# A change to a kernel

A Trainium2 kernel in Tile for eight cores. Each change is traced through the code before it is run; then its result is given, and at the end why.

## The inputs

From the reference program:

~~~python
D_MODEL = 1024
BATCH = 1
SEQ = 1024
DEPTH = 1
HEAD_DIM = 64
N_FOX_HEADS = 8
N_SB_HEADS = 8
FOX_WIDTH = N_FOX_HEADS * HEAD_DIM
SB_WIDTH = N_SB_HEADS * HEAD_DIM
MIX_WIDTH = FOX_WIDTH + SB_WIDTH
IN_COLS = 3 * FOX_WIDTH + 3 * SB_WIDTH + N_FOX_HEADS
Q_BLOCK = 128
N_MEM = 256
N_MEM_HEADS = 4
MEM_HEAD_DIM = D_MODEL // N_MEM_HEADS
D_FF = ((8 * D_MODEL // 3 + 255) // 256) * 256
CONV_WIDTH = 3
EPS = 1e-6
kernel_name = "hybrid_fox_stickbreak_memxattn_convffn"
_drawn_inputs = setup_float32
def setup_float32(seed: int = 0) -> dict:
    key = jax.random.key(0)
    ks = jax.random.split(key, 24)
    f32 = jnp.float32
    def nrm(k, shape, fan_in):
        return jax.random.normal(k, shape, f32) * (fan_in ** -0.5)
    def gain(k, shape):
        return 1.0 + 0.02 * jax.random.normal(k, shape, f32)
    return {
        "x": jax.random.normal(ks[0], (BATCH, SEQ, D_MODEL), f32),
        "mem": jax.random.normal(ks[1], (BATCH, N_MEM, D_MODEL), f32),
        "attn_norm_g": gain(ks[2], (DEPTH, D_MODEL)),
        "w_in": nrm(ks[3], (DEPTH, D_MODEL, IN_COLS), D_MODEL),
        "b_forget": jnp.linspace(1.0, 6.0, N_FOX_HEADS, dtype=f32)[None, :]
                    + 0.1 * jax.random.normal(ks[4], (DEPTH, N_FOX_HEADS), f32),
        "fox_out_g": gain(ks[5], (DEPTH, FOX_WIDTH)),
        "sb_out_g": gain(ks[6], (DEPTH, SB_WIDTH)),
        "w_out": nrm(ks[7], (DEPTH, MIX_WIDTH, D_MODEL), MIX_WIDTH),
        "xattn_norm_g": gain(ks[8], (DEPTH, D_MODEL)),
        "mem_norm_g": gain(ks[9], (DEPTH, D_MODEL)),
        "w_mq": nrm(ks[10], (DEPTH, D_MODEL, D_MODEL), D_MODEL),
        "w_mkv": nrm(ks[11], (DEPTH, D_MODEL, 2 * D_MODEL), D_MODEL),
        "w_mo": nrm(ks[12], (DEPTH, D_MODEL, D_MODEL), D_MODEL),
        "ffn_norm_g": gain(ks[13], (DEPTH, D_MODEL)),
        "w_up": nrm(ks[14], (DEPTH, D_MODEL, 2 * D_FF), D_MODEL),
        "conv_w": nrm(ks[15], (DEPTH, CONV_WIDTH, 2 * D_FF), CONV_WIDTH),
        "conv_b": 0.02 * jax.random.normal(ks[16], (DEPTH, 2 * D_FF), f32),
        "w_down": nrm(ks[17], (DEPTH, D_FF, D_MODEL), D_FF),
        "final_norm_g": gain(ks[18], (D_MODEL,)),
    }
def setup_float32(seed=0):
    import zlib
    import numpy as np
    out = dict(_drawn_inputs(seed))
    spreads = {}
    factors = {'attn_norm_g': 2.669,
     'fox_out_g': 5.226,
     'sb_out_g': 5.088,
     'xattn_norm_g': 8.0,
     'mem_norm_g': 8.0,
     'ffn_norm_g': 4.772,
     'conv_b': 4.984,
     'final_norm_g': 2.903}
    for name, (base, spread) in spreads.items():
        noise = np.random.default_rng([zlib.crc32(name.encode()), seed]).standard_normal(out[name].shape)
        drawn = base * np.exp(spread * noise) if base else spread * noise
        out[name] = __import__('jax').numpy.asarray(drawn.astype(out[name].dtype))
    for name, factor in factors.items():
        out[name] = (out[name] * factor).astype(out[name].dtype)
    return out
def setup_inputs():
    return {k: jnp.asarray(v).astype(jnp.bfloat16) for k, v in setup_float32(0).items()}
~~~

## The kernel

This version passes the check below. Parts that the changes do not touch are left out, as marked.

~~~python
import numpy as np
import concourse.bass as bass
import concourse.tile as tile
from concourse import mybir
BF = mybir.dt.bfloat16
F32 = mybir.dt.float32
F16 = mybir.dt.float16
ACT = mybir.ActivationFunctionType
ALU = mybir.AluOpType
AX = mybir.AxisListType
RG = [list(range(8))]
EPS = 1e-6
NEG = -1.0e30
D = 1024
NF = 44
EIGHT = ("core_a", "core_b", "hbm")
HEAD = ("core_a", "core_b")
def input_shard_spec():
    return {
        "b_forget": (None, EIGHT),
        "mem": (None, "hbm", None),
        "w_mq": (None, None, HEAD),
        "w_mo": (None, HEAD, None),
    }
def kernel(tc, ins, outs):
# ... lines 26 to 42 left out
    with top:
        cst = top.enter_context(tc.tile_pool(name="cst", bufs=1))
        sml = top.enter_context(tc.tile_pool(name="sml", bufs=1))
        big = top.enter_context(tc.tile_pool(name="big", bufs=1))
        K = 1024
        WUP_AT = [0, 8, 16, 24, 48, 32, 40, 61, 69]
        WDN_AT = [77, 81, 85, 89, 93, 97, 101, 105, 109, 113, 117]
        gp = nc.gpsimd
        SYNC, NOSYNC = mybir.DependencyClass.Sync, mybir.DependencyClass.NoSync
        def after(inst, others, cls=NOSYNC):
            for o in others:
                tc.add_manual_dep(inst.ins, o.ins.name, mybir.DependencyInfo(cls, mybir.DependencyReason.DATA))
            return inst
        table = {"load": None, "used": []}
        def tables(name):
            ld = nc.scalar.preload_act_table_set(name)
            after(ld, table["used"] + ([table["load"]] if table["load"] else []))
            table["load"], table["used"] = ld, []
        def act(*a, **k):
            i_ = after(nc.scalar.activation(*a, **k), [table["load"]])
            table["used"].append(i_)
            return i_
        tables("sigmoid_and_others")
        bulk = []
        def bulk_load(**k):
            i_ = nc.sync.dma_start(**k)
            if len(bulk) >= 3:
                after(i_, [bulk[-3]], SYNC)
            bulk.append(i_)
        P1 = [[1, 128]]
        def const(name, dt, shape=(128, 128), pool=cst):
            return pool.tile(list(shape), dt, name=name)
        onesh = const("onesh", F16)
        gp.memset(onesh[:], 1.0)
        jh = const("jh", F16)
        gp.affine_select(out=jh[:], in_=onesh[:], pattern=P1, compare_op=ALU.is_equal, fill=0.0,
                         base=-127, channel_multiplier=1)
        identh = const("identh", F16)
        gp.affine_select(out=identh[:], in_=onesh[:], pattern=P1, compare_op=ALU.is_equal, fill=0.0,
                         base=0, channel_multiplier=-1)
        mhalf = const("mhalf", F32, (128, 1))
        nc.vector.memset(mhalf[:], -0.5)
        xown = sml.tile([128, D], BF, name="xown")
        xoT = sml.tile([128, 8, 128], BF, name="xoT")
        presb = sml.tile([128, 128], F32, name="presb")
        wout = big.tile([128, 8, D], BF, name="wout", offset=81 * K)
        a_all = big.tile([128, 8, 8, 128], F16, name="a_all", offset=97 * K)
        b_all = big.tile([128, 8, D], F16, name="b_all", offset=113 * K)
        oT = sml.tile([128, 8, 128], F16, name="oT")
        oTr = sml.tile([128, 8, 128], F16, name="oTr")
        gT = cst.tile([128, 84], F32, name="gT")
        cwT = cst.tile([128, 132], F32, name="cwT")
        gfin = cst.tile([128, D], BF, name="gfin")
        ab = ExitStack()
        pa = ab.enter_context(tc.tile_pool(name="pa", bufs=1))
        wk = ab.enter_context(tc.tile_pool(name="wk", bufs=2))
        psA = ab.enter_context(tc.tile_pool(name="psA", bufs=1, space=bass.MemoryType.PSUM))
        sel8 = pa.tile([8, 8, 128], F32, name="sel8")
        Es = []
        for n in range(2):
            E = pa.tile([128, D + 1], F32, name=f"E{n}")
            nc.vector.memset(E[:, 0:1], 1.0)
            Es.append(E)
        def tr_ps():
            return psA.tile([128, 8, 128], F16, name="trp", tag="tr", bufs=1)
        def mm_ps():
            return psA.tile([128, 512], F32, name="mmp", tag="mm", bufs=3)
        def s_ps():
            return psA.tile([128, D], F32, name="sp", tag="s", bufs=2)
        xs = big.tile([128, 8, D], BF, name="xs", offset=16 * K)
        xT = big.tile([128, 8, D], F16, name="xT", offset=32 * K)
        wi = big.tile([128, 8, 385], BF, name="wi", offset=48 * K)
        ncb = big.tile([128, D], F32, name="ncb", offset=56 * K + 512)
        g0 = pa.tile([8, 128], BF, name="g0")
        g1 = pa.tile([76, 128], BF, name="g1")
        g2 = pa.tile([88, 128], BF, name="g2")
        g3 = pa.tile([44, 128], BF, name="g3")
        def rows(ap):
            return ap.flatten().rearrange("(a b) -> a b", b=128)
        def load_x(t):
            nc.sync.dma_start(out=xs[:, t, :], in_=x[t * 128:(t + 1) * 128, :])
        def load_wi(slot, j):
            nc.sync.dma_start(out=wi[:, :, slot * 64:slot * 64 + 64],
                              in_=w_in[:, bass.ds(pid * 64 + 512 * j, 64)].rearrange("(k p) c -> p k c", p=128))
        nc.scalar.dma_start(out=g0[:], in_=rows(ins["attn_norm_g"][:, :]))
        bfg = sml.tile([128, 1], BF, name="bfg")
        nc.scalar.dma_start(out=bfg[:], in_=ins["b_forget"][:, :].broadcast_to([128, 1]))
        for t in range(4):
            load_x(t)
        for slot, j in ((0, 0), (1, 3), (2, 1), (3, 4)):
            load_wi(slot, j)
        for t in range(4, 8):
            load_x(t)
        load_wi(4, 5)
        load_wi(5, 2)
        nc.sync.dma_start(out=wi[:, :, 384:385], in_=w_in[:, bass.ds(pid + 3072, 1)].rearrange("(k p) c -> p k c", p=128))
        ms = pa.tile([128, D], BF, name="ms")
        wq = big.tile([128, 8, 256], BF, name="wq", offset=61 * K)
        wkv = big.tile([128, 8, 2, 256], BF, name="wkv", offset=65 * K)
        wo = big.tile([128, 2, D], BF, name="wo", offset=73 * K)
# ... lines 143 to 162 left out
        def load_up(c, pool):
            t_ = pool.tile([128, 8, 2, 256], BF, name=f"wup{c}", **({"offset": WUP_AT[c] * K} if c < 9 else {}))
            for g in range(2):
                bulk_load(out=t_[:, :, g, :],
                          in_=w_up[:, g * 2816 + c * 256:g * 2816 + c * 256 + 256].rearrange("(k p) c -> p k c", p=128))
            wup[c] = t_
        for c in range(2):
            load_up(c, big)
        gps = mm_ps()
        nc.tensor.matmul(gps[:, 0:8], g0[:], identh[0:8, 0:8], start=True, stop=True)
        g_attn = cst.tile([128, 8], F32, name="g_attn")
        nc.vector.tensor_scalar_mul(g_attn[:], gps[:, 0:8], 1.0 / 32)
        gab = g_attn[:].unsqueeze(2).to_broadcast([128, 8, 128])
        junk = wk.tile([128, D], BF, name="junk", tag="junk", bufs=1)
        rx = sml.tile([128, 8], F32, name="rx")
        def rstd32(src, name, dst):
            ss = sml.tile([128, 1], F32, name=name + "_s")
            se = sml.tile([128, 1], F32, name=name + "_e")
            nc.scalar.activation(junk[:], src, ACT.Square, scale=1.0 / 1024, accum_out=ss[:])
            nc.vector.tensor_scalar_add(se[:], ss[:], EPS / 1024)
            gp.tensor_tensor(dst, se[:], mhalf[:], ALU.pow)
        def x_tile(t):
            i = 7 - t
            r = rx[:, t:t + 1]
            rstd32(xs[:, t, :], f"x{t}", r)
            jr = wk.tile([128, 128], F16, name="jr", tag="jr", bufs=3)
            nc.vector.tensor_scalar_mul(jr[:], jh[:], r)
            tp = s_ps()
            for k in range(8):
                nc.tensor.matmul(tp[:, k * 128:(k + 1) * 128], xs[:, t, k * 128:(k + 1) * 128], jr[:], start=True, stop=True)
            nc.vector.tensor_tensor(xT[:, :, i * 128:(i + 1) * 128], tp[:].rearrange("p (k q) -> p k q", k=8), gab, ALU.mult)
        qT = pa.tile([128, D], F16, name="qT")
        kT = pa.tile([128, D], F16, name="kT")
        vv = pa.tile([128, 8, 129], F16, name="vv")
        nc.vector.memset(vv[:, :, 128:129], 1.0)
        bf32 = sml.tile([128, 1], F32, name="bf32")
        nc.vector.tensor_copy(bf32[:], bfg[:])
        tt = sml.tile([128, 8], F32, name="tt")
        def qk(half_, j):
            sl = slice(half_ * 512, half_ * 512 + 512)
            ps = mm_ps()
            for k in range(8):
                nc.tensor.matmul(ps[:], wi[:, k, j * 128:(j + 1) * 128], xT[:, k, sl], start=(k == 0), stop=(k == 7))
            if j == 0:
                nc.scalar.mul(qT[:, sl], ps[:], 0.125)
            else:
                nc.vector.tensor_copy(kT[:, sl], ps[:])
        def vproj(i):
            ps = mm_ps()
            for k in range(8):
                nc.tensor.matmul(ps[:, 0:129], xT[:, k, i * 128:(i + 1) * 128], wi[:, k, 256:385], start=(k == 0), stop=(k == 7))
            nc.scalar.activation(tt[:, 7 - i:8 - i], ps[:, 128:129], ACT.Identity, bias=bf32[:])
            nc.scalar.copy(vv[:, i, 0:128], ps[:, 0:128])
        negc = sml.tile([128, 8], F32, name="negc")
        def gates():
            ab_ = sml.tile([128, 8], F32, name="ab_")
            ex = sml.tile([128, 8], F32, name="ex")
            ln = sml.tile([128, 8], F32, name="ln")
            mn = sml.tile([128, 8], F32, name="mn")
            nlf = sml.tile([128, 8], F32, name="nlf")
            nc.scalar.activation(ab_[:], tt[:], ACT.Abs)
            act(ex[:], ab_[:], ACT.Exp, scale=-1.0)
            act(ln[:], ex[:], ACT.Ln, bias=1.0)
            gp.tensor_scalar_min(mn[:], tt[:], 0.0)
            gp.tensor_tensor(nlf[:], ln[:], mn[:], ALU.subtract)
            cps = mm_ps()
            nc.tensor.matmul(cps[:, 0:8], cumt[:], nlf[:], start=True, stop=False, skip_group_check=True)
            for t in range(7):
                nc.tensor.matmul(cps[:, t + 1:8], onesf[:], nlf[:, t:t + 1].to_broadcast([128, 7 - t]), start=False,
                                 stop=(t == 6), skip_group_check=True)
            nc.scalar.copy(negc[:], cps[:, 0:8])
            rps = mm_ps()
            nc.tensor.matmul(rps[0:8, 0:128], negc[:], identf[:], start=True, stop=True)
            crow = sml.tile([8, 128], F32, name="crow")
            nc.scalar.copy(crow[:], rps[0:8, 0:128])
            for h_ in (1, 0):
                bps = mm_ps()
                for q_ in range(4):
                    nc.tensor.matmul(bps[:, q_ * 128:(q_ + 1) * 128], sel8[:, 7 - (h_ * 4 + q_), :], crow[:], start=True, stop=True)
                nc.scalar.copy(ncb[:, h_ * 512:h_ * 512 + 512], bps[:])
        osb = pa.tile([128, 8, 128], F16, name="osb")
        def scores(i, lo, mask):
            n = D - i * 128
            zp = s_ps()
            for a in range(0, n, 512):
                e = min(n, a + 512)
                nc.tensor.matmul(zp[:, a:e], qT[lo:lo + 64, i * 128:(i + 1) * 128], kT[lo:lo + 64, i * 128 + a:i * 128 + e],
                                 start=True, stop=(a > 0), skip_group_check=True)
            nc.tensor.matmul(zp[:, 0:128], identh[:], mask[:], start=False, stop=True, skip_group_check=True)
            return zp, n
        keeps = {}
        KEEP_AT = {0: 16, 1: 20, 2: 24, 3: 27.5}
        def sb_keep(i):
            zp, n = scores(i, 64, mqks)
            if i in KEEP_AT:
                keep = big.tile([128, n], F32, name=f"keep{i}", offset=int(KEEP_AT[i] * K))
            else:
                keep = pa.tile([128, n], F32, name=f"keep{i}")
            act(keep[:], zp[:, 0:n], ACT.Sigmoid, scale=-1.0)
            keeps[i] = keep
        sas = {}
        def sb_scan(i):
            n = D - i * 128
            E = Es[i % 2]
            nc.vector.tensor_tensor_scan(E[:, 1:n + 1], keeps[i][:], keeps[i][:], 1.0, ALU.mult, ALU.bypass)
            a_ = wk.tile([128, D], F16, name="a_", tag="a_")
            gp.tensor_tensor(a_[:, 0:n], E[:, 0:n], E[:, 1:n + 1], ALU.subtract)
            sas[i] = a_
        def sb_pv(i):
            nb = 8 - i
            a_ = sas[i]
            tp = tr_ps()
            for j in range(nb):
                nc.tensor.transpose(tp[:, j, :], a_[:, j * 128:(j + 1) * 128], identh[:])
            aT = wk.tile([128, 8, 128], F16, name="aT", tag="aT")
            nc.scalar.copy(aT[:, 0:nb, :], tp[:, 0:nb, :])
            op = mm_ps()
            for j in range(nb):
                nc.tensor.matmul(op[:, 0:64], aT[:, j, :], vv[:, i + j, 0:64], start=(j == 0), stop=(j == nb - 1))
            nc.scalar.copy(osb[:, i, 64:128], op[:, 0:64])
        mx = sml.tile([128, 8], F32, name="mx")
        dm = pa.tile([128, 8, 128], BF, name="dm")
        def fox_max(i):
            sp, n = scores(i, 0, mqk)
            jk = wk.tile([128, D], BF, name="jk", tag="junk", bufs=1)
            nc.vector.tensor_tensor_reduce(jk[:, 0:n], sp[:, 0:n], ncb[:, i * 128:D], 1.0, -3.0e38, ALU.add, ALU.max,
                                           mx[:, i:i + 1])
            nc.vector.tensor_scalar(dm[:, i, :], identh[:], mx[:, i:i + 1], -1.0, ALU.mult, ALU.mult)
        def fox_half(half_):
            base = half_ * 4
            pts = {}
            for j in range(7, base - 1, -1):
                nq = min(4, j - base + 1)
                sp = mm_ps()
                nc.tensor.matmul(sp[:, 0:nq * 128], kT[0:64, j * 128:(j + 1) * 128],
                                 qT[0:64, base * 128:(base + nq) * 128], start=True, stop=False, skip_group_check=True)
                nc.tensor.matmul(sp[:, 0:nq * 128], onesb[:], dm[:, base:base + nq, :], start=False,
                                 stop=(j - base >= 4), skip_group_check=True)
                if j - base < 4:
                    q_ = j - base
                    nc.tensor.matmul(sp[:, q_ * 128:(q_ + 1) * 128], identh[:], mkq[:], start=False, stop=True,
                                     skip_group_check=True)
                pt = wk.tile([128, 512], F16, name="pt", tag="pt", bufs=8)
                act(pt[:, 0:nq * 128], sp[:, 0:nq * 128], ACT.Exp, bias=negc[:, 7 - j:8 - j])
                pts[j] = pt
            for q_ in range(4):
                i = base + q_
                op = mm_ps()
                for j in range(i, 8):
                    nc.tensor.matmul(op[:, 0:65], pts[j][:, q_ * 128:(q_ + 1) * 128], vv[:, j, 64:129],
                                     start=(j == i), stop=(j == 7))
                rd = wk.tile([128, 1], F32, name="rd", tag="rd")
                nc.vector.reciprocal(rd[:], op[:, 64:65])
                nc.scalar.activation(osb[:, i, 0:64], op[:, 0:64], ACT.Copy, scale=rd[:])
        def gains():
            gps = mm_ps()
            nc.tensor.matmul(gps[:, 0:76], g1[:], identh[0:76, 0:76], start=True, stop=True)
            nc.tensor.matmul(gps[:, 128:216], g2[:], identh[0:88, 0:88], start=True, stop=True)
            nc.tensor.matmul(gps[:, 256:300], g3[:], identh[0:44, 0:44], start=True, stop=True)
            nc.scalar.copy(gT[:, 8:84], gps[:, 0:76])
            nc.scalar.copy(cwT[:, 0:88], gps[:, 128:216])
            nc.scalar.copy(cwT[:, 88:132], gps[:, 256:300])
        g_x, g_mem, g_ffn, g_o = (gT[:, 8 * i:8 * i + 8] for i in range(1, 5))
        cbT = gT[:, 40:84]
        a_s = pa.tile([128, 8, 128], F16, name="a_s")
        b_s = pa.tile([128, D], F16, name="b_s")
        mT = pa.tile([128, 8, 128], F16, name="mT")
        def memory_norm():
            gm32 = sml.tile([128, 8], F32, name="gm32")
            nc.vector.tensor_scalar_mul(gm32[:], g_mem, 1.0 / 32)
            r = sml.tile([128, 1], F32, name="rmem")
            rstd32(ms[:], "mem", r[:])
            jr = wk.tile([128, 128], F16, name="jr", tag="jr", bufs=3)
            nc.vector.tensor_scalar_mul(jr[:], identh[:], r[:])
            tp = s_ps()
            for k in range(8):
                nc.tensor.matmul(tp[:, k * 128:(k + 1) * 128], ms[:, k * 128:(k + 1) * 128], jr[:], start=True, stop=True)
            nc.vector.tensor_tensor(mT[:], tp[:].rearrange("p (k q) -> p k q", k=8),
                                    gm32[:].unsqueeze(2).to_broadcast([128, 8, 128]), ALU.mult)
        def memory_fold():
            kvT = pa.tile([128, 2, 2, 128], F16, name="kvT")
            for j in range(2):
                ps = mm_ps()
                for c in range(2):
                    for k in range(8):
                        nc.tensor.matmul(ps[:, c * 128:(c + 1) * 128], wkv[:, k, j, c * 128:(c + 1) * 128], mT[:, k, :],
                                         start=(k == 0), stop=(k == 7))
                nc.scalar.copy(kvT[:, j, :, :], ps[:, 0:256])
            wqT = big.tile([128, 2, D], BF, name="wqT", offset=77 * K)
            for c in range(2):
                tp = s_ps()
                for k in range(8):
                    nc.tensor.matmul(tp[:, k * 128:(k + 1) * 128], wq[:, k, c * 128:(c + 1) * 128], identh[:], start=True, stop=True)
                if c:
                    nc.scalar.copy(wqT[:, c, :], tp[:])
                else:
                    nc.vector.tensor_copy(wqT[:, c, :], tp[:])
            gx16 = sml.tile([128, 8], F32, name="gx16")
            nc.vector.tensor_scalar_mul(gx16[:], g_x, 1.0 / 16)
            for hf in range(2):
                ps = mm_ps()
                for k4 in range(4):
                    k = hf * 4 + k4
                    for c in range(2):
                        nc.tensor.matmul(ps[:, k4 * 128:(k4 + 1) * 128], wqT[:, c, k * 128:(k + 1) * 128], kvT[:, 0, c, :],
                                         start=(c == 0), stop=(c == 1))
                nc.vector.tensor_tensor(a_s[:, hf * 4:hf * 4 + 4, :], ps[:].rearrange("p (k m) -> p k m", k=4),
                                        gx16[:, hf * 4:hf * 4 + 4].unsqueeze(2).to_broadcast([128, 4, 128]), ALU.mult)
            for hf in range(2):
                ps = mm_ps()
                for c in range(2):
                    nc.tensor.matmul(ps[:], kvT[:, 1, c, :], wo[:, c, hf * 512:hf * 512 + 512], start=(c == 0), stop=(c == 1))
                nc.scalar.copy(b_s[:, hf * 512:hf * 512 + 512], ps[:])
        def send_ab():
            with tc.collective(replica_groups=RG, shared_outs=[a_all[:], b_all[:]], sems=2) as cc:
                i0 = cc.remote_dma_broadcast_einops(a_all[:], a_s[:], remote_sem=cc.sems[0], repeat="R p k m -> S p R k m")
                i1 = cc.remote_dma_broadcast_einops(b_all[:], b_s[:], remote_sem=cc.sems[1], repeat="R p f -> S p R f")
                cc.wait_inc(cc.sems[0], i0, acquire=[a_all[:]])
                cc.wait_inc(cc.sems[1], i1, acquire=[b_all[:]])
        presi = sml.tile([128, 1], F32, name="presi")
        def own_rows():
            ro_ = sml.tile([128, 1], F32, name="ro_")
            pres = sml.tile([128, 1], F32, name="pres")
            gp.tensor_copy(ro_[:], rx[:, bass.ds(pid, 1)])
            nc.vector.tensor_scalar(pres[:], ro_[:], 1.0 / 32, 1.0, ALU.mult, ALU.min)
            nc.vector.reciprocal(presi[:], pres[:])
            dg = wk.tile([128, 128], F32, name="dg", tag="dg", bufs=2)
            nc.vector.tensor_scalar_mul(dg[:], identf[:], pres[:])
            ps = mm_ps()
            nc.tensor.matmul(ps[:, 0:128], onesf[:], dg[:], start=True, stop=True)
            nc.vector.tensor_copy(presb[:], ps[:, 0:128])
            tp = s_ps()
            for k in range(8):
                nc.tensor.matmul(tp[:, k * 128:(k + 1) * 128], xown[:, k * 128:(k + 1) * 128], identh[:], start=True, stop=True)
            nc.scalar.copy(xoT[:], tp[:].rearrange("p (k q) -> p k q", k=8))
        for t in range(4):
            x_tile(t)
        onesb = const("onesb", BF)
        nc.vector.memset(onesb[:], 1.0)
        onesf = const("onesf", F32)
        nc.vector.memset(onesf[:], 1.0)
        epsx = const("epsx", F32, (128, 1))
        nc.vector.memset(epsx[:], EPS / 1024)
        epsc = const("epsc", F32, (128, 1))
        nc.vector.memset(epsc[:], EPS)
# ... lines 408 to 413 left out
        mkq = const("mkq", BF)
        cumt = const("cumt", F32)
        gp.affine_select(out=mqks[:], in_=zb[:], pattern=P1, compare_op=ALU.is_gt,
                         fill=NEG, base=0, channel_multiplier=-1)
        gp.affine_select(out=cumt[:], in_=onesf[:], pattern=[[-1, 128]], compare_op=ALU.is_ge,
                         fill=0.0, base=0, channel_multiplier=1)
        gp.affine_select(out=mqk[:], in_=zb[:], pattern=P1, compare_op=ALU.is_ge,
                         fill=NEG, base=0, channel_multiplier=-1)
        gp.affine_select(out=mkq[:], in_=zb[:], pattern=[[-1, 128]], compare_op=ALU.is_ge,
                         fill=NEG, base=0, channel_multiplier=1)
        identf = const("identf", F32)
# ... lines 425 to 427 left out
        gp.memset(half[0:64, 0:64], 1.0 / 512)
        gp.memset(half[64:128, 64:128], 1.0 / 512)
        hm8 = const("hm8", F32, (128, 8))
        hm = const("hm", F32, (128, 1))
        gp.memset(hm8[:], 1.0)
        gp.memset(hm8[:, 0:1], 0.0)
        gp.tensor_copy(hm[:], hm8[:, bass.ds(pid, 1)])
        gp.affine_select(out=sel8[:], in_=onesf[0:8, :].unsqueeze(1).to_broadcast([8, 8, 128]), pattern=[[1, 8], [0, 128]],
                         compare_op=ALU.is_equal, fill=0.0, base=0, channel_multiplier=-1)
        qk(1, 0)
        x_tile(4)
        x_tile(5)
        qk(1, 1)
        x_tile(6)
        x_tile(7)
        for i in (7, 6, 5, 4):
            sb_keep(i)
        qk(0, 0)
        qk(0, 1)
        for i in range(7, -1, -1):
            vproj(i)
        for i in (7, 6, 5, 4):
            sb_scan(i)
        for i in (3, 2, 1, 0):
            sb_keep(i)
        tables("natural_log_exp_and_others")
        gates()
        gains()
        memory_norm()
        sb_scan(3)
        sb_pv(7)
        sb_pv(6)
        memory_fold()
        send_ab()
        for i in (7, 6, 5, 4):
            fox_max(i)
        sb_scan(2)
        sb_pv(5)
        fox_half(1)
        sb_pv(4)
        fox_max(3)
        sb_pv(3)
        fox_max(2)
        sb_scan(1)
        fox_max(1)
        sb_pv(2)
        fox_max(0)
        sb_scan(0)
        sb_pv(1)
        fox_half(0)
        sb_pv(0)
        own_rows()
        for hf in (1, 0):
            tp = tr_ps()
            for i in range(4 * hf, 4 * hf + 4):
                nc.tensor.transpose(tp[:, 7 - i, :], osb[:, i, :], jh[:])
            s_ = slice(4 * (1 - hf), 4 * (1 - hf) + 4)
            nc.vector.tensor_copy(oT[:, s_, :], tp[:, s_, :])
        with tc.collective(replica_groups=RG, shared_outs=[oTr[:]], sems=1) as cc:
            i0 = cc.remote_dma_broadcast_einops(oTr[:], oT[:], remote_sem=cc.sems[0], rearrange="R p S f -> S p R f")
            cc.wait_inc(cc.sems[0], i0, acquire=[oTr[:]])
        ab.close()
        wk = top.enter_context(tc.tile_pool(name="wk2", bufs=2))
        pc = top.enter_context(tc.tile_pool(name="pc", bufs=1, reuse_waits="tile"))
        for c in range(2, 9):
            load_up(c, big)
        for c in range(9, 11):
            load_up(c, pc)
        x1T = pc.tile([128, 8, 128], F32, name="x1T")
        x2T = pc.tile([128, 8, 128], F32, name="x2T")
        h3T = pc.tile([128, 8, 130], F16, name="h3T")
        mixT = pc.tile([128, 8, 128], F16, name="mixT")
        h2T = pc.tile([128, 8, 128], F16, name="h2T")
        hsnd = pc.tile([128, 16], F16, name="hsnd")
        hrcv = pc.tile([128, 8, 16], F16, name="hrcv")
        cx = ExitStack()
        psC = cx.enter_context(tc.tile_pool(name="psC", bufs=1, space=bass.MemoryType.PSUM))
        def half_ps():
            return psC.tile([128, 4, 128], F32, name="hp", tag="h", bufs=4)
        def stat_ps():
            return psC.tile([128, 128], F32, name="st", tag="st", bufs=2)
        def rstd_act(ps, n, name):
            l_ = wk.tile([128, n], F32, name=name + "_l")
            r_ = wk.tile([128, n], F32, name=name + "_r")
            act(l_[:], ps, ACT.Ln, bias=epsc[:])
            act(r_[:], l_[:], ACT.Exp, scale=-0.5)
            return r_
        H4 = (slice(0, 4), slice(4, 8))
        sq = wk.tile([128, 8, 128], BF, name="sq", tag="sq", bufs=2)
# ... lines 517 to 521 left out
        oTg = wk.tile([128, 8, 128], F32, name="oTg", tag="f4", bufs=2)
# ... lines 523 to 526 left out
        sq1 = wk.tile([128, 8, 128], BF, name="sq1", tag="sq", bufs=2)
# ... lines 528 to 540 left out
        scl = sml.tile([128, 1], F32, name="scl")
        nscl = sml.tile([128, 1], F32, name="nscl")
        nc.vector.tensor_tensor(scl[:], r1[:], presi[:], ALU.mult)
        nc.vector.tensor_scalar_mul(nscl[:], scl[:], -1.0)
        lps = [psC.tile([128, 512], F32, name="lp", tag="h", bufs=4) for _ in range(2)]
# ... lines 546 to 549 left out
        pn = wk.tile([128, 8, 128], F16, name="pn", tag="pn", bufs=1)
        mx4 = sml.tile([128, 4], F32, name="mx4")
        nm4 = sml.tile([128, 4], F32, name="nm4")
        den = sml.tile([128, 4], F32, name="den")
        rden = sml.tile([128, 4], F32, name="rden")
        pe = wk.tile([128, 4, 256], F16, name="pe", tag="pe", bufs=1)
        pT = wk.tile([128, 8, 128], F16, name="pT", tag="pT", bufs=1)
        tp = psC.tile([128, 8, 128], F16, name="tp2", tag="t", bufs=1)
        for hf in range(2):
# ... lines 559 to 572 left out
        sq2 = wk.tile([128, 8, 128], BF, name="sq2", tag="sq", bufs=2)
# ... lines 574 to 584 left out
        x2g = wk.tile([128, 8, 128], F32, name="x2g", tag="f4", bufs=2)
# ... lines 586 to 598 left out
        for c in range(11):
            t_ = big.tile([128, 2, D], BF, name=f"wdn{c}", offset=WDN_AT[c] * K)
# ... lines 601 to 604 left out
        psF = fx.enter_context(tc.tile_pool(name="psF", bufs=1, space=bass.MemoryType.PSUM))
        d0 = psF.tile([128, 512], F32, name="d0", tag="d0")
        d1 = psF.tile([128, 512], F32, name="d1", tag="d1")
# ... lines 608 to 611 left out
        def up_main(j, lo):
            u = psF.tile([128, 130], F32, name="u", tag="u", bufs=6)
            g, jj = divmod(j, 22)
            w = wup[jj // 2]
            for k in range(8):
                nc.tensor.matmul(u[:, lo:130], w[:, k, g, jj % 2 * 128:jj % 2 * 128 + 128], h3T[:, k, lo:130],
                                 start=(k == 0), stop=(k == 7))
            return u
        def up_halo(j, u):
            g, jj = divmod(j, 22)
            w = wup[jj // 2]
            for k in range(8):
                nc.tensor.matmul(u[:, 0:2], w[:, k, g, jj % 2 * 128:jj % 2 * 128 + 128], h3T[:, k, 0:2],
                                 start=(k == 0), stop=(k == 7))
        def conv(j, u):
            y0 = wk.tile([128, 128], F32, name="y0", tag="y0", bufs=3)
            nc.scalar.activation(y0[:], u[:, 2:130], ACT.Identity, bias=cbT[:, j:j + 1], scale=cwT[:, 88 + j:89 + j])
            y1 = wk.tile([128, 128], F32, name="y1", tag="y1", bufs=3)
            nc.vector.scalar_tensor_tensor(y1[:], u[:, 1:129], cwT[:, 44 + j:45 + j], y0[:], ALU.mult, ALU.add)
            y2 = wk.tile([128, 128], BF, name="y2", tag="y2", bufs=4)
            nc.vector.scalar_tensor_tensor(y2[:], u[:, 0:128], cwT[:, j:j + 1], y1[:], ALU.mult, ALU.add)
            return y2
        def down(j, act):
            for hf, dd in enumerate((d0, d1)):
                nc.tensor.matmul(dd[:], act[:], wdn[j // 2][:, j % 2, hf * 512:hf * 512 + 512], start=False, stop=(j == 21),
                                 skip_group_check=True)
        pend = []
        us = {}
        EARLY = 3
# ... lines 641 to 643 left out
        for j in range(22):
# ... lines 645 to 651 left out
            sg = wk.tile([128, 128], BF, name="sg", tag="sg")
            act(sg[:], ys[0][:], ACT.Silu)
            gv = wk.tile([128, 128], BF, name="gv", tag="gv", bufs=4)
# ... lines 655 to 660 left out
        y = pc.tile([128, D], BF, name="y")
        junk2 = wk.tile([128, 512], BF, name="junk2", tag="junk2", bufs=1)
        ss3 = sml.tile([128, 2], F32, name="ss3")
        for hf, dd in enumerate((d0, d1)):
            nc.scalar.activation(junk2[:], dd[:], ACT.Square, scale=1.0 / 32, accum_out=ss3[:, hf:hf + 1])
        v3 = sml.tile([128, 1], F32, name="v3")
        nc.vector.scalar_tensor_tensor(v3[:], ss3[:, 0:1], EPS, ss3[:, 1:2], ALU.add, ALU.add)
        r3 = sml.tile([128, 1], F32, name="r3")
        nc.gpsimd.tensor_tensor(r3[:], v3[:], mhalf[:], ALU.pow)
        for hf, dd in enumerate((d0, d1)):
            s_ = slice(hf * 512, hf * 512 + 512)
            nc.vector.scalar_tensor_tensor(y[:, s_], dd[:], r3[:], gfin[:, s_], ALU.mult, ALU.mult)
        yall = big.tile([128, 8, D], BF, name="yall", offset=0)
# ... lines 674 to 680 left out
~~~

## The check

Each version is built for the chip and then run in the instruction-level simulator with its race detector on. The run must end, and the outputs must be finite and agree with the reference within bounds. A version can fail by a data race, a semaphore race, a deadlock, NaN or inf, wrong values, a read of memory that it has not written, or a refusal by the build. The simulator fills memory that was never written with NaN and refuses most reads of bytes that still belong to an earlier tile. Tile gives a tile its slot at its first write; tiles of one tag take their slots in the order in which the code first writes them, while other ready work may be reordered; a deadlock over slots is found when the kernel is built.

## Change 1, to the kernel above

~~~diff
--- before.py
+++ after.py
@@ -97,7 +97,6 @@
         pa = ab.enter_context(tc.tile_pool(name="pa", bufs=1))
         wk = ab.enter_context(tc.tile_pool(name="wk", bufs=2))
         psA = ab.enter_context(tc.tile_pool(name="psA", bufs=1, space=bass.MemoryType.PSUM))
-        sel8 = pa.tile([8, 8, 128], F32, name="sel8")
         Es = []
         for n in range(2):
             E = pa.tile([128, D + 1], F32, name=f"E{n}")
@@ -112,7 +111,7 @@
         xs = big.tile([128, 8, D], BF, name="xs", offset=16 * K)
         xT = big.tile([128, 8, D], F16, name="xT", offset=32 * K)
         wi = big.tile([128, 8, 385], BF, name="wi", offset=48 * K)
-        ncb = big.tile([128, D], F32, name="ncb", offset=56 * K + 512)
+        wis = big.tile([128, 8, 385], F16, name="wis", offset=54 * K + 64)
         g0 = pa.tile([8, 128], BF, name="g0")
         g1 = pa.tile([76, 128], BF, name="g1")
         g2 = pa.tile([88, 128], BF, name="g2")
@@ -127,11 +126,11 @@
         nc.scalar.dma_start(out=g0[:], in_=rows(ins["attn_norm_g"][:, :]))
         bfg = sml.tile([128, 1], BF, name="bfg")
         nc.scalar.dma_start(out=bfg[:], in_=ins["b_forget"][:, :].broadcast_to([128, 1]))
-        for t in range(4):
+        for t in range(6):
             load_x(t)
         for slot, j in ((0, 0), (1, 3), (2, 1), (3, 4)):
             load_wi(slot, j)
-        for t in range(4, 8):
+        for t in range(6, 8):
             load_x(t)
         load_wi(4, 5)
         load_wi(5, 2)
@@ -168,29 +167,47 @@
             wup[c] = t_
         for c in range(2):
             load_up(c, big)
-        gps = mm_ps()
-        nc.tensor.matmul(gps[:, 0:8], g0[:], identh[0:8, 0:8], start=True, stop=True)
+        man = ExitStack()
+        man.enter_context(tc.manual_schedule(engines={mybir.EngineType.PE, mybir.EngineType.Activation,
+                                                      mybir.EngineType.DVE, mybir.EngineType.Pool}))
+        def warm(n):
+            du = mm_ps()
+            for _ in range(n):
+                nc.tensor.matmul(du[:], onesh[:], onesh[:].unsqueeze(1).to_broadcast([128, 4, 128]), start=True, stop=True)
         g_attn = cst.tile([128, 8], F32, name="g_attn")
-        nc.vector.tensor_scalar_mul(g_attn[:], gps[:, 0:8], 1.0 / 32)
-        gab = g_attn[:].unsqueeze(2).to_broadcast([128, 8, 128])
+        ncb = big.tile([128, D], F32, name="ncb", offset=48 * K)
         junk = wk.tile([128, D], BF, name="junk", tag="junk", bufs=1)
         rx = sml.tile([128, 8], F32, name="rx")
         def rstd32(src, name, dst):
             ss = sml.tile([128, 1], F32, name=name + "_s")
             se = sml.tile([128, 1], F32, name=name + "_e")
             nc.scalar.activation(junk[:], src, ACT.Square, scale=1.0 / 1024, accum_out=ss[:])
-            nc.vector.tensor_scalar_add(se[:], ss[:], EPS / 1024)
+            gp.tensor_scalar_add(se[:], ss[:], EPS / 1024)
             gp.tensor_tensor(dst, se[:], mhalf[:], ALU.pow)
-        def x_tile(t):
-            i = 7 - t
-            r = rx[:, t:t + 1]
-            rstd32(xs[:, t, :], f"x{t}", r)
+        xps = {}
+        def xa(t):
+            rstd32(xs[:, t, :], f"x{t}", rx[:, t:t + 1])
+        def xb(t):
             jr = wk.tile([128, 128], F16, name="jr", tag="jr", bufs=3)
-            nc.vector.tensor_scalar_mul(jr[:], jh[:], r)
+            nc.vector.tensor_scalar_mul(jr[:], jh[:], rx[:, t:t + 1])
             tp = s_ps()
             for k in range(8):
                 nc.tensor.matmul(tp[:, k * 128:(k + 1) * 128], xs[:, t, k * 128:(k + 1) * 128], jr[:], start=True, stop=True)
-            nc.vector.tensor_tensor(xT[:, :, i * 128:(i + 1) * 128], tp[:].rearrange("p (k q) -> p k q", k=8), gab, ALU.mult)
+            xps[t] = tp
+        def xc(t, eng):
+            i = 7 - t
+            src = xps[t][:].rearrange("p (k q) -> p k q", k=8)
+            dst = xT[:, :, i * 128:(i + 1) * 128]
+            if eng == "a":
+                nc.scalar.copy(dst, src)
+            else:
+                nc.vector.tensor_copy(dst, src)
+        def gain_in():
+            gps = mm_ps()
+            nc.tensor.matmul(gps[:, 0:8], g0[:], identh[0:8, 0:8], start=True, stop=True)
+            nc.vector.tensor_scalar_mul(g_attn[:], gps[:, 0:8], 1.0 / 32)
+        def gain_w(lo, hi):
+            gp.tensor_tensor(wis[:, :, lo:hi], wi[:, :, lo:hi], g_attn[:].unsqueeze(2).to_broadcast([128, 8, hi - lo]), ALU.mult)
         qT = pa.tile([128, D], F16, name="qT")
         kT = pa.tile([128, D], F16, name="kT")
         vv = pa.tile([128, 8, 129], F16, name="vv")
@@ -202,7 +219,7 @@
             sl = slice(half_ * 512, half_ * 512 + 512)
             ps = mm_ps()
             for k in range(8):
-                nc.tensor.matmul(ps[:], wi[:, k, j * 128:(j + 1) * 128], xT[:, k, sl], start=(k == 0), stop=(k == 7))
+                nc.tensor.matmul(ps[:], wis[:, k, j * 128:(j + 1) * 128], xT[:, k, sl], start=(k == 0), stop=(k == 7))
             if j == 0:
                 nc.scalar.mul(qT[:, sl], ps[:], 0.125)
             else:
@@ -210,36 +227,38 @@
         def vproj(i):
             ps = mm_ps()
             for k in range(8):
-                nc.tensor.matmul(ps[:, 0:129], xT[:, k, i * 128:(i + 1) * 128], wi[:, k, 256:385], start=(k == 0), stop=(k == 7))
+                nc.tensor.matmul(ps[:, 0:129], xT[:, k, i * 128:(i + 1) * 128], wis[:, k, 256:385], start=(k == 0), stop=(k == 7))
             nc.scalar.activation(tt[:, 7 - i:8 - i], ps[:, 128:129], ACT.Identity, bias=bf32[:])
             nc.scalar.copy(vv[:, i, 0:128], ps[:, 0:128])
         negc = sml.tile([128, 8], F32, name="negc")
-        def gates():
+        nlf = sml.tile([128, 8], F32, name="nlf")
+        def gates1():
             ab_ = sml.tile([128, 8], F32, name="ab_")
             ex = sml.tile([128, 8], F32, name="ex")
             ln = sml.tile([128, 8], F32, name="ln")
             mn = sml.tile([128, 8], F32, name="mn")
-            nlf = sml.tile([128, 8], F32, name="nlf")
             nc.scalar.activation(ab_[:], tt[:], ACT.Abs)
             act(ex[:], ab_[:], ACT.Exp, scale=-1.0)
             act(ln[:], ex[:], ACT.Ln, bias=1.0)
-            gp.tensor_scalar_min(mn[:], tt[:], 0.0)
-            gp.tensor_tensor(nlf[:], ln[:], mn[:], ALU.subtract)
+            nc.vector.tensor_scalar_min(mn[:], tt[:], 0.0)
+            nc.vector.tensor_tensor(nlf[:], ln[:], mn[:], ALU.subtract)
+        def gates2():
             cps = mm_ps()
             nc.tensor.matmul(cps[:, 0:8], cumt[:], nlf[:], start=True, stop=False, skip_group_check=True)
             for t in range(7):
                 nc.tensor.matmul(cps[:, t + 1:8], onesf[:], nlf[:, t:t + 1].to_broadcast([128, 7 - t]), start=False,
                                  stop=(t == 6), skip_group_check=True)
             nc.scalar.copy(negc[:], cps[:, 0:8])
+        crow = sml.tile([8, 128], F32, name="crow")
+        def gates3():
             rps = mm_ps()
             nc.tensor.matmul(rps[0:8, 0:128], negc[:], identf[:], start=True, stop=True)
-            crow = sml.tile([8, 128], F32, name="crow")
             nc.scalar.copy(crow[:], rps[0:8, 0:128])
-            for h_ in (1, 0):
-                bps = mm_ps()
-                for q_ in range(4):
-                    nc.tensor.matmul(bps[:, q_ * 128:(q_ + 1) * 128], sel8[:, 7 - (h_ * 4 + q_), :], crow[:], start=True, stop=True)
-                nc.scalar.copy(ncb[:, h_ * 512:h_ * 512 + 512], bps[:])
+        def gates4(h_):
+            bps = mm_ps()
+            for q_ in range(4):
+                nc.tensor.matmul(bps[:, q_ * 128:(q_ + 1) * 128], identf[0:8, 7 - (h_ * 4 + q_):8 - (h_ * 4 + q_)].to_broadcast([8, 128]), crow[:], start=True, stop=True)
+            nc.scalar.copy(ncb[:, h_ * 512:h_ * 512 + 512], bps[:])
         osb = pa.tile([128, 8, 128], F16, name="osb")
         def scores(i, lo, mask):
             n = D - i * 128
@@ -265,8 +284,10 @@
             n = D - i * 128
             E = Es[i % 2]
             nc.vector.tensor_tensor_scan(E[:, 1:n + 1], keeps[i][:], keeps[i][:], 1.0, ALU.mult, ALU.bypass)
-            a_ = wk.tile([128, D], F16, name="a_", tag="a_")
-            gp.tensor_tensor(a_[:, 0:n], E[:, 0:n], E[:, 1:n + 1], ALU.subtract)
+            a_ = pa.tile([128, n], F16, name=f"a_{i}")
+            for a in range(0, n, 512):
+                e = min(n, a + 512)
+                gp.tensor_tensor(a_[:, a:e], E[:, a:e], E[:, a + 1:e + 1], ALU.subtract)
             sas[i] = a_
         def sb_pv(i):
             nb = 8 - i
@@ -288,32 +309,31 @@
             nc.vector.tensor_tensor_reduce(jk[:, 0:n], sp[:, 0:n], ncb[:, i * 128:D], 1.0, -3.0e38, ALU.add, ALU.max,
                                            mx[:, i:i + 1])
             nc.vector.tensor_scalar(dm[:, i, :], identh[:], mx[:, i:i + 1], -1.0, ALU.mult, ALU.mult)
-        def fox_half(half_):
+        pts = {}
+        def fox_p(half_, j):
             base = half_ * 4
-            pts = {}
-            for j in range(7, base - 1, -1):
-                nq = min(4, j - base + 1)
-                sp = mm_ps()
-                nc.tensor.matmul(sp[:, 0:nq * 128], kT[0:64, j * 128:(j + 1) * 128],
-                                 qT[0:64, base * 128:(base + nq) * 128], start=True, stop=False, skip_group_check=True)
-                nc.tensor.matmul(sp[:, 0:nq * 128], onesb[:], dm[:, base:base + nq, :], start=False,
-                                 stop=(j - base >= 4), skip_group_check=True)
-                if j - base < 4:
-                    q_ = j - base
-                    nc.tensor.matmul(sp[:, q_ * 128:(q_ + 1) * 128], identh[:], mkq[:], start=False, stop=True,
-                                     skip_group_check=True)
-                pt = wk.tile([128, 512], F16, name="pt", tag="pt", bufs=8)
-                act(pt[:, 0:nq * 128], sp[:, 0:nq * 128], ACT.Exp, bias=negc[:, 7 - j:8 - j])
-                pts[j] = pt
-            for q_ in range(4):
-                i = base + q_
-                op = mm_ps()
-                for j in range(i, 8):
-                    nc.tensor.matmul(op[:, 0:65], pts[j][:, q_ * 128:(q_ + 1) * 128], vv[:, j, 64:129],
-                                     start=(j == i), stop=(j == 7))
-                rd = wk.tile([128, 1], F32, name="rd", tag="rd")
-                nc.vector.reciprocal(rd[:], op[:, 64:65])
-                nc.scalar.activation(osb[:, i, 0:64], op[:, 0:64], ACT.Copy, scale=rd[:])
+            nq = min(4, j - base + 1)
+            sp = mm_ps()
+            nc.tensor.matmul(sp[:, 0:nq * 128], kT[0:64, j * 128:(j + 1) * 128],
+                             qT[0:64, base * 128:(base + nq) * 128], start=True, stop=False, skip_group_check=True)
+            nc.tensor.matmul(sp[:, 0:nq * 128], onesb[:], dm[:, base:base + nq, :], start=False,
+                             stop=(j - base >= 4), skip_group_check=True)
+            if j - base < 4:
+                q_ = j - base
+                nc.tensor.matmul(sp[:, q_ * 128:(q_ + 1) * 128], identh[:], mkq[:], start=False, stop=True,
+                                 skip_group_check=True)
+            pt = wk.tile([128, 512], F16, name="pt", tag="pt", bufs=8)
+            act(pt[:, 0:nq * 128], sp[:, 0:nq * 128], ACT.Exp, bias=negc[:, 7 - j:8 - j])
+            pts[half_, j] = pt
+        def fox_o(half_, q_):
+            i = half_ * 4 + q_
+            op = mm_ps()
+            for j in range(i, 8):
+                nc.tensor.matmul(op[:, 0:65], pts[half_, j][:, q_ * 128:(q_ + 1) * 128], vv[:, j, 64:129],
+                                 start=(j == i), stop=(j == 7))
+            rd = wk.tile([128, 1], F32, name="rd", tag="rd")
+            nc.vector.reciprocal(rd[:], op[:, 64:65])
+            nc.scalar.activation(osb[:, i, 0:64], op[:, 0:64], ACT.Copy, scale=rd[:])
         def gains():
             gps = mm_ps()
             nc.tensor.matmul(gps[:, 0:76], g1[:], identh[0:76, 0:76], start=True, stop=True)
@@ -339,17 +359,19 @@
                 nc.tensor.matmul(tp[:, k * 128:(k + 1) * 128], ms[:, k * 128:(k + 1) * 128], jr[:], start=True, stop=True)
             nc.vector.tensor_tensor(mT[:], tp[:].rearrange("p (k q) -> p k q", k=8),
                                     gm32[:].unsqueeze(2).to_broadcast([128, 8, 128]), ALU.mult)
-        def memory_fold():
-            kvT = pa.tile([128, 2, 2, 128], F16, name="kvT")
-            for j in range(2):
+        kvT = pa.tile([128, 2, 2, 128], F16, name="kvT")
+        wqT = big.tile([128, 2, D], BF, name="wqT", offset=77 * K)
+        gx16 = sml.tile([128, 8], F32, name="gx16")
+        def fold_kv(j):
+            if True:
                 ps = mm_ps()
                 for c in range(2):
                     for k in range(8):
                         nc.tensor.matmul(ps[:, c * 128:(c + 1) * 128], wkv[:, k, j, c * 128:(c + 1) * 128], mT[:, k, :],
                                          start=(k == 0), stop=(k == 7))
                 nc.scalar.copy(kvT[:, j, :, :], ps[:, 0:256])
-            wqT = big.tile([128, 2, D], BF, name="wqT", offset=77 * K)
-            for c in range(2):
+        def fold_wq(c):
+            if True:
                 tp = s_ps()
                 for k in range(8):
                     nc.tensor.matmul(tp[:, k * 128:(k + 1) * 128], wq[:, k, c * 128:(c + 1) * 128], identh[:], start=True, stop=True)
@@ -357,9 +379,10 @@
                     nc.scalar.copy(wqT[:, c, :], tp[:])
                 else:
                     nc.vector.tensor_copy(wqT[:, c, :], tp[:])
-            gx16 = sml.tile([128, 8], F32, name="gx16")
-            nc.vector.tensor_scalar_mul(gx16[:], g_x, 1.0 / 16)
-            for hf in range(2):
+        def fold_a(hf):
+            if hf == 0:
+                nc.vector.tensor_scalar_mul(gx16[:], g_x, 1.0 / 16)
+            if True:
                 ps = mm_ps()
                 for k4 in range(4):
                     k = hf * 4 + k4
@@ -368,7 +391,8 @@
                                          start=(c == 0), stop=(c == 1))
                 nc.vector.tensor_tensor(a_s[:, hf * 4:hf * 4 + 4, :], ps[:].rearrange("p (k m) -> p k m", k=4),
                                         gx16[:, hf * 4:hf * 4 + 4].unsqueeze(2).to_broadcast([128, 4, 128]), ALU.mult)
-            for hf in range(2):
+        def fold_b(hf):
+            if True:
                 ps = mm_ps()
                 for c in range(2):
                     nc.tensor.matmul(ps[:], kvT[:, 1, c, :], wo[:, c, hf * 512:hf * 512 + 512], start=(c == 0), stop=(c == 1))
@@ -395,8 +419,31 @@
             for k in range(8):
                 nc.tensor.matmul(tp[:, k * 128:(k + 1) * 128], xown[:, k * 128:(k + 1) * 128], identh[:], start=True, stop=True)
             nc.scalar.copy(xoT[:], tp[:].rearrange("p (k q) -> p k q", k=8))
-        for t in range(4):
-            x_tile(t)
+        xa(0)
+        warm(14)
+        gain_in()
+        xa(1)
+        xb(0)
+        xa(2)
+        xb(1)
+        xc(0, "d")
+        xa(3)
+        xb(2)
+        xc(1, "d")
+        warm(2)
+        xa(4)
+        xb(3)
+        xc(2, "d")
+        gain_w(0, 128)
+        warm(2)
+        xa(5)
+        xb(4)
+        xc(3, "d")
+        gain_w(128, 256)
+        xb(5)
+        xc(4, "d")
+        xa(6)
+        xa(7)
         onesb = const("onesb", BF)
         nc.vector.memset(onesb[:], 1.0)
         onesf = const("onesf", F32)
@@ -432,51 +479,86 @@
         gp.memset(hm8[:], 1.0)
         gp.memset(hm8[:, 0:1], 0.0)
         gp.tensor_copy(hm[:], hm8[:, bass.ds(pid, 1)])
-        gp.affine_select(out=sel8[:], in_=onesf[0:8, :].unsqueeze(1).to_broadcast([8, 8, 128]), pattern=[[1, 8], [0, 128]],
-                         compare_op=ALU.is_equal, fill=0.0, base=0, channel_multiplier=-1)
         qk(1, 0)
-        x_tile(4)
-        x_tile(5)
+        xb(6)
+        xc(5, "d")
+        xb(7)
+        xc(6, "a")
         qk(1, 1)
-        x_tile(6)
-        x_tile(7)
+        xc(7, "a")
+        gain_w(256, 385)
+        sb_keep(7)
+        sb_keep(6)
+        qk(0, 0)
+        sb_scan(7)
+        sb_scan(6)
+        sb_keep(5)
+        sb_keep(4)
+        qk(0, 1)
+        sb_scan(5)
+        sb_scan(4)
         for i in (7, 6, 5, 4):
-            sb_keep(i)
-        qk(0, 0)
-        qk(0, 1)
-        for i in range(7, -1, -1):
             vproj(i)
-        for i in (7, 6, 5, 4):
-            sb_scan(i)
-        for i in (3, 2, 1, 0):
-            sb_keep(i)
+        sb_keep(0)
+        sb_scan(0)
+        sb_pv(7)
+        sb_keep(1)
+        sb_pv(6)
+        vproj(3)
+        vproj(2)
+        sb_scan(1)
+        sb_keep(2)
+        vproj(1)
+        vproj(0)
+        sb_keep(3)
         tables("natural_log_exp_and_others")
-        gates()
+        gates1()
         gains()
+        sb_pv(5)
+        gates2()
         memory_norm()
+        sb_pv(4)
+        gates3()
+        sb_scan(2)
+        fold_kv(0)
+        gates4(0)
+        gates4(1)
+        fold_kv(1)
+        sb_pv(0)
+        fox_max(0)
+        fox_max(1)
+        fold_wq(0)
+        fold_wq(1)
+        fox_max(2)
+        fox_max(3)
         sb_scan(3)
-        sb_pv(7)
-        sb_pv(6)
-        memory_fold()
+        sb_pv(1)
+        fold_a(0)
+        fold_a(1)
+        fold_b(0)
+        fold_b(1)
+        fox_p(0, 7)
+        fox_p(0, 6)
         send_ab()
-        for i in (7, 6, 5, 4):
-            fox_max(i)
-        sb_scan(2)
-        sb_pv(5)
-        fox_half(1)
-        sb_pv(4)
-        fox_max(3)
+        fox_max(4)
+        fox_p(0, 5)
+        fox_p(0, 4)
+        fox_max(5)
+        sb_pv(2)
+        fox_p(0, 3)
+        fox_p(0, 2)
+        fox_max(6)
+        fox_p(0, 1)
+        fox_p(0, 0)
+        fox_max(7)
         sb_pv(3)
-        fox_max(2)
-        sb_scan(1)
-        fox_max(1)
-        sb_pv(2)
-        fox_max(0)
-        sb_scan(0)
-        sb_pv(1)
-        fox_half(0)
-        sb_pv(0)
+        for q_ in (3, 2, 1, 0):
+            fox_o(0, q_)
+        for j in (7, 6, 5, 4):
+            fox_p(1, j)
         own_rows()
+        for q_ in (3, 2, 1, 0):
+            fox_o(1, q_)
         for hf in (1, 0):
             tp = tr_ps()
             for i in range(4 * hf, 4 * hf + 4):
@@ -486,6 +568,7 @@
         with tc.collective(replica_groups=RG, shared_outs=[oTr[:]], sems=1) as cc:
             i0 = cc.remote_dma_broadcast_einops(oTr[:], oT[:], remote_sem=cc.sems[0], rearrange="R p S f -> S p R f")
             cc.wait_inc(cc.sems[0], i0, acquire=[oTr[:]])
+        man.close()
         ab.close()
         wk = top.enter_context(tc.tile_pool(name="wk2", bufs=2))
         pc = top.enter_context(tc.tile_pool(name="pc", bufs=1, reuse_waits="tile"))
~~~

### Trace

1. Hunks in order.
   - `sel8` removed (4096 B of `pa`).
   - `ncb` moves to 48K; new F16 `wis` at 54K+64.
   - Six x tiles load before the first `wi` columns.
   - PE, Activation, DVE and Pool are traced under `manual_schedule`; `warm` writes tag `mm`.
   - `x_tile` splits into `xa`/`xb`/`xc`; the gain moves from `xT` to `wis` on Pool.
   - `qk` and `vproj` read `wis`.
   - `gates` splits into four parts; a broadcast `identf` column replaces `sel8`.
   - `a_` becomes one `pa` tile per i, computed in 512-column pieces.
   - `fox_half` splits into `fox_p`/`fox_o` with a shared `pts`; `memory_fold` splits into `fold_*`.
   - The main sequence is reordered; `man.close()` comes before `ab.close()`.

2. Offsets in `big`. `wi` is 8·385·2 = 6160 B at 49152, ending at 55312. `wis` starts at 55360 and ends at 61520, below `wq` at 62464. `ncb` takes 49152–53248, inside `wi`. The first write of `ncb` is the copy in `gates4`. The last read of `wi` is `gain_w(256, 385)`, traced long before, so the slot can be released first. `wup4` (48K–56K) overlaps `wi`, `ncb` and part of `wis`; its load is traced after `fox_max(7)` and `vproj(0)`, their last reads.

3. Space. `pa` gains 128·(1+…+8)·2 = 9216 B and loses 4096; `wk` loses 2·2048. Net +1024 B. Visible sums, padded to 32 B: `big` 132096 (129K); `pa` 8256+1024+2048+4096+2080+5120+2048+2048+6144+1024+9216 = 43104; `wk` 2048+768+4096+8192+64+1024 = 16192; `cst` about 7232; `sml` about 10624. That totals 209248 B against about 208 KiB. About 3.6 KB remains while `pa` and `wk` are open. Tiles on left-out lines cannot be counted, so this total is not exact; the printed lines fit.

4. Is the arithmetic the same? `rstd32` gives 32/rms. `xT` now holds x·32/rms without gain, and `wis` holds w·g/32, through `nc.vector.tensor_scalar_mul(g_attn[:], gps[:, 0:8], 1.0 / 32)`. The product is unchanged. `xT` values are around 32 and `wis` around 0.003, both normal F16 numbers. The gain sits on (partition, k) for both `xT` and `wi`, so `g_attn[:].unsqueeze(2)` matches the contraction index.

5. Is every `wis` column written before its read? `gain_w(0,128)` and `(128,256)` precede `qk(1,0)` and `qk(1,1)`; `(256,385)` precedes the first `vproj`. Their union is 0..385. `gain_in` writes `g_attn` before all three. Pool reads only SBUF here; its new `tensor_scalar_add` also takes SBUF operands.

6. `gates4`. For `h_`=0, `q_`=0 the stationary operand is column 7 of `identf[0:8]` repeated 128 times, so out[m,n] = crow[7,n], the same as `sel8[:, 7, :]`. For `h_`=1, `q_`=3 it is column 0. Both operands are fp32 on 8 partitions starting at 0. The zero step is in a free dimension of SBUF, so dim 0 still steps one row. `identf` was already read by the old `gates`.

7. `warm`: 128 stationary columns and 4·128 = 512 moving columns fill one bank, and each matmul has `start=True`. Nothing reads `du`. The next user of that slot starts with a PE write, and the Trainium skill's TensorE page has matmuls start and complete in program order. No stale sum survives the next `start=True`.

8. Can fixed engine order deadlock on tag `s` (2 buffers)? xb0, xb1, xc0, xb2, xc1, xb3, xc2, xb4, xc3, xb5, xc4; then xb6 finds tiles 5 and 6 live, xc5, xb7 finds 6 and 7, xc6, xc7. At most two are live. Every later `s_ps` is read within the same function. Since `xc(0)` is traced before `xb(2)`, PE's wait points backwards in the trace.

9. Tag `mm` (3): each function but `warm` reads its tile before another function allocates. Tag `tr` (1): `sb_pv` copies out before the next allocation, as does the final loop. Tag `jr`: consumed by its own `xb` or by `memory_norm`. PSUM is 1+3+4 = 8 banks, as before.

10. Tag `junk` (1): `jk` must wait for the long-lived `junk`. Its last writer is `memory_norm()`, which precedes `fox_max(0)`; no `rstd32` follows. That rules out a cycle that could arise if `memory_norm` came later, behind ACT work that waits on `fox_max(0)`.

11. Tag `pt` (8): `fox_p(0, 7..0)` fills exactly eight. `fox_o(0, 3..0)` reads them all before `fox_p(1, 7)` takes a ninth. For j=1, nq=2 writes columns 0..255, and `fox_o(0,q)` reads j ≥ q only, so q=1 is the highest slice read. For half 1, j=4 gives nq=1, read by q=0 only.

12. Order of data. `fox_p(0,7)` reads `dm[:, 0:4]`, after `fox_max(0..3)`; `fox_p(1,·)` comes after `fox_max(4..7)`. `fox_max(0)` reads all of `ncb`, after `gates4(0)` and `gates4(1)`. `sb_keep(7..4)` needs the upper half of `qT`/`kT`, from xc0–3 and both `qk(1,·)`. `sb_keep(0)` follows `qk(0,1)`. `sb_pv(4)` needs `vv` 4..7; `sb_pv(0)` comes after `vproj(0)`. Each `sb_scan(i)` precedes `sb_pv(i)`.

13. Does `E` get overwritten early? `Es[0]` serves 6, 4, 0, 2 and `Es[1]` 7, 5, 1, 3. Each subtraction is traced before the next scan into that tile, so Tile sees the read before the overwrite. `keep0` at 16K needs `xs` released; `xb(7)` and `xa(7)` are earlier.

14. Tables. All Sigmoid calls, ending with `sb_keep(3)`, precede `tables("natural_log_exp_and_others")`; Exp and Ln come after. Fold order holds: `fold_a` after `fold_kv(0)` and both `fold_wq`; `fold_b` after `fold_kv(1)`.

15. Collective under fixed Pool order. If the wait in `send_ab()` holds Pool, does anything its send needs sit behind it? `a_s` and `b_s` come from DVE and ACT, both traced before. The last Pool subtraction, in `sb_scan(3)`, is earlier as well. All cores run the same order, so none withholds its send. How `manual_schedule` treats the collective's own instructions is not printed.

16. Weighing. No fault is found. The riskiest new access is `ncb` written over `wi`, closed by `gain_w(256, 385)` standing before `gates4`. Residual risk lies in uncounted SBUF bytes and in the collective inside the fixed schedule. The version is forecast to pass.

Verdict before the run: it passes the check (chance of passing: 80 in 100).

### Result

The version passed the check.

## Why change 1 passed

A near version deadlocked:

~~~text
concourse.bass_interp.DeadlockException: Deadlock detected!
Tile a__597 (needed by I-598, InstTensorTensor from kernel.py::291) is waiting for a slot of tag 'a_' (without tag= or offset=, a tile's tag is its name) of pool 'wk' (bufs=2); all of that tag's slots are held by a__496, a__549.
Tile wup3_1129 (needed by I-1130, InstDMACopy from kernel.py::68) is waiting for a slot of tag 'offset=24576 bytes=8192 bufs=1 align_bytes=32' of pool 'big' (bufs=1); live tiles on the bytes of that tag's free slots: keep2_604, keep3_632.
If the tiles on a line above must be live at the same time, raise bufs= for their tag or give some of them another tag.
[cut]
~~~

From that version to this one (the hunks that bear on the fault; 5 others are left out):

~~~diff
--- before.py
+++ after.py
@@ -286,5 +285,5 @@
             E = Es[i % 2]
             nc.vector.tensor_tensor_scan(E[:, 1:n + 1], keeps[i][:], keeps[i][:], 1.0, ALU.mult, ALU.bypass)
-            a_ = wk.tile([128, D], F16, name="a_", tag="a_")
+            a_ = pa.tile([128, n], F16, name=f"a_{i}")
             for a in range(0, n, 512):
                 e = min(n, a + 512)
~~~

The change could most easily have broken where a Pool subtraction waits for a buffer whose release needs later Pool work. What prevents it is `a_ = pa.tile([128, n], F16, name=f"a_{i}")`: eight names, one slot each, so no subtraction waits for an older `a_`.

The near version kept `wk.tile([128, D], F16, name="a_", tag="a_")` with two slots. Counting tiles and instructions back through the printed order, with two subtractions at 598 and 599 before `keep2_604`, makes `a__597` the tile of `sb_scan(1)`, `a__549` that of `sb_scan(0)` and `a__496` that of `sb_scan(4)`.

The cycle, read from the code (the message names only the slots), is then:
- the subtraction of `sb_scan(1)` waits for `a__496`, which `sb_pv(4)` frees;
- on PE, `sb_pv(4)` stands behind `memory_norm()`;
- that function's matmuls need `jr`, scaled by `r` from `gp.tensor_tensor(dst, se[:], mhalf[:], ALU.pow)`;
- on Pool, this pow stands behind the subtraction.

The `wup3_1129` line looks like a consequence: `keep2_604` and `keep3_632` await `sb_scan(2)` and `sb_scan(3)`, later on DVE than `jr`.

In the kernel before the change the same two-slot tag was safe because other work was free to move; its printed order also puts `sb_pv(7)`, which frees the slot for `sb_scan(5)`, after `memory_norm()`. The deciding rule, slots per tag under a fixed engine order, comes from the code and the message. Tile found the deadlock while building, so nothing reached a chip.

The trace in hindsight. Recounted: `wis` ends at 61520, `pa` totals 43104 B, `wk` 16192 B, and the eight `a_` tiles take 9216 B.

The deciding point was only half reached. Step 1 notes one `a_` tile per i and step 3 charges its bytes. Steps 8 to 11 test slots of other tags, and step 13 tests `E` and the release of `xs` for `keep0`. None says that two `a_` slots would close a cycle through `memory_norm()`, so the line named in step 16 is not the one that mattered most.

Step 3 rested partly on left-out `cst` lines; the build settles that space. Step 15 left the collective's wait open: `cc.wait_inc` itself by default executes nothing and holds no engine where it stands.

To carry over. When a change fixes engine order and moves a tile's readers later, follow each tag with few slots from the blocked writer to the reader that frees it, and check whether that reader waits on work queued behind the writer on its own engine.
